# Filler matmuls that keep the tensor engine busy between the first layer's output projection and the attention layer

A Trainium2 kernel in raw Bass, reviewed for correctness before it was run.

## The reference

~~~python
import math
import jax, jax.numpy as jnp
from jax import lax
import numpy as np
D_MODEL = 2048
BATCH = 1
SEQ = 256
DEPTH = 2
GRID_W = 64
CTX_LEN = 256
N_MIXERS = 2
EPS = 1e-6
GLA_HEADS = 4
GLA_KEY_DIM = D_MODEL // 2
GLA_VAL_DIM = D_MODEL
GLA_DK = GLA_KEY_DIM // GLA_HEADS
GLA_DV = GLA_VAL_DIM // GLA_HEADS
GLA_GATE_RANK = 16
GLA_GATE_NORM = 16.0
GLA_CHUNK = 64
GLA_IN_DIM = 2 * GLA_KEY_DIM + 2 * GLA_VAL_DIM
DIFF_HEAD_DIM = 128
DIFF_HEADS = D_MODEL // (2 * DIFF_HEAD_DIM)
DIFF_VAL_DIM = 2 * DIFF_HEAD_DIM
DIFF_WIDTH = DIFF_HEADS * DIFF_VAL_DIM
DIFF_IN_DIM = 4 * DIFF_WIDTH
Q_BLOCK = 128
ROPE_BASE = 10000.0
kernel_name = "hybrid_gla_diffattn_prefix_dit"
def rmsnorm(x, w):
    xf = x.astype(jnp.float32)
    y = xf * lax.rsqrt(jnp.mean(xf * xf, axis=-1, keepdims=True) + EPS)
    return (y * w.astype(jnp.float32)).astype(x.dtype)
def adaln(cond, w, b):
    m = jax.nn.silu(cond) @ w + b
    return jnp.split(m, 3, axis=-1)
def axial_rope_tables(n_tokens):
    rows_n = n_tokens // GRID_W
    row = jnp.repeat(jnp.arange(rows_n), GRID_W).astype(jnp.float32)
    col = jnp.tile(jnp.arange(GRID_W), rows_n).astype(jnp.float32)
    half = DIFF_HEAD_DIM // 2
    inv_freq = ROPE_BASE ** (-jnp.arange(0, half, 2, dtype=jnp.float32) / half)
    ang_r = row[:, None] * inv_freq
    ang_c = col[:, None] * inv_freq
    ang = jnp.concatenate([ang_r, ang_r, ang_c, ang_c], axis=-1)
    return jnp.cos(ang), jnp.sin(ang)
def apply_axial_rope(t, cos, sin):
    q4 = DIFF_HEAD_DIM // 4
    x1, x2, x3, x4 = t[..., :q4], t[..., q4:2 * q4], t[..., 2 * q4:3 * q4], t[..., 3 * q4:]
    rot = jnp.concatenate([-x2, x1, -x4, x3], axis=-1)
    cb = cos[None, :, None, None, :]
    sb = sin[None, :, None, None, :]
    return (t * cb + rot * sb).astype(t.dtype)
def gla_scan(q, k, v, log_a, s0):
    b_, t_, h_, _ = q.shape
    dv = v.shape[-1]
    n = t_ // GLA_CHUNK
    def chunks(t):
        return t.astype(jnp.float32).reshape(b_, n, GLA_CHUNK, h_, t.shape[-1]).transpose(1, 0, 3, 2, 4)
    lower = jnp.tril(jnp.ones((GLA_CHUNK, GLA_CHUNK), dtype=bool))
    def step(S, inp):
        qc, kc, vc, ac = inp
        bcum = jnp.cumsum(ac, axis=-2)
        o_inter = jnp.einsum('bhid,bhde->bhie', qc * jnp.exp(bcum), S)
        rel = bcum[:, :, :, None, :] - bcum[:, :, None, :, :]
        decay = jnp.exp(jnp.where(lower[:, :, None], rel, -jnp.inf))
        scores = jnp.einsum('bhid,bhjd,bhijd->bhij', qc, kc, decay)
        o_intra = jnp.einsum('bhij,bhje->bhie', scores, vc)
        b_last = bcum[:, :, -1:, :]
        S_new = jnp.exp(b_last[:, :, 0, :])[..., None] * S + jnp.einsum(
            'bhjd,bhje->bhde', kc * jnp.exp(b_last - bcum), vc)
        return S_new, o_inter + o_intra
    s_fin, o = lax.scan(step, s0, (chunks(q), chunks(k), chunks(v), chunks(log_a)))
    o = o.transpose(1, 0, 3, 2, 4).reshape(b_, t_, h_, dv)
    return o, s_fin
def gla_bidir(q, k, v, la_f, la_b, s0_f, s0_b):
    o_f, s_f = gla_scan(q, k, v, la_f, s0_f)
    fl = lambda t: jnp.flip(t, axis=1)
    o_b, s_b = gla_scan(fl(q), fl(k), fl(v), fl(la_b), s0_b)
    return o_f + fl(o_b), s_f, s_b
def gla_mixer(h, hc, w_in, gate_a1, gate_a2, gate_b, gn_w, w_out, need_ctx):
    def project(t):
        bt, tt = t.shape[:2]
        p = t @ w_in
        q, k, v, g = jnp.split(p, [GLA_KEY_DIM, 2 * GLA_KEY_DIM, 2 * GLA_KEY_DIM + GLA_VAL_DIM], axis=-1)
        q = q.reshape(bt, tt, GLA_HEADS, GLA_DK) * (GLA_DK ** -0.5)
        k = k.reshape(bt, tt, GLA_HEADS, GLA_DK)
        v = v.reshape(bt, tt, GLA_HEADS, GLA_DV)
        tf = t.astype(jnp.float32)
        las = [(jax.nn.log_sigmoid((tf @ gate_a1[d]) @ gate_a2[d] + gate_b[d]) / GLA_GATE_NORM
                ).reshape(bt, tt, GLA_HEADS, GLA_DK) for d in range(2)]
        return q, k, v, g, las[0], las[1]
    def finish(o, g):
        bt, tt = o.shape[:2]
        o = rmsnorm(o, gn_w).reshape(bt, tt, GLA_VAL_DIM).astype(g.dtype)
        return (o * jax.nn.silu(g)) @ w_out
    b_ = h.shape[0]
    zeros = jnp.zeros((b_, GLA_HEADS, GLA_DK, GLA_DV), jnp.float32)
    qc, kc, vc, gc, lafc, labc = project(hc)
    o_c, s_f, s_b = gla_bidir(qc, kc, vc, lafc, labc, zeros, zeros)
    q, k, v, g, laf, lab = project(h)
    o, _, _ = gla_bidir(q, k, v, laf, lab, s_f, s_b)
    y = finish(o, g)
    yc = finish(o_c, gc) if need_ctx else None
    return y, yc
def diff_attend(qb, k_all, v_all, lam):
    s = jnp.einsum('bqhmd,bkhmd->bhmqk', qb, k_all) * (DIFF_HEAD_DIM ** -0.5)
    p = jax.nn.softmax(s, axis=-1)
    a = p[:, :, 0] - lam * p[:, :, 1]
    return jnp.einsum('bhqk,bkhe->bqhe', a, v_all)
def diff_mixer(h, hc, w_in, qn_w, kn_w, lam_v, subln_w, w_out, lambda_init, cos, sin, need_ctx):
    def project(t):
        bt, tt = t.shape[:2]
        q, k, v, g = jnp.split(t @ w_in, 4, axis=-1)
        q = rmsnorm(q.reshape(bt, tt, DIFF_HEADS, 2, DIFF_HEAD_DIM), qn_w)
        k = rmsnorm(k.reshape(bt, tt, DIFF_HEADS, 2, DIFF_HEAD_DIM), kn_w)
        v = v.reshape(bt, tt, DIFF_HEADS, DIFF_VAL_DIM)
        return q, k, v, g
    lv = lam_v.astype(jnp.float32)
    lam = jnp.exp(jnp.sum(lv[0] * lv[1])) - jnp.exp(jnp.sum(lv[2] * lv[3])) + lambda_init
    q, k, v, g = project(h)
    q = apply_axial_rope(q, cos, sin)
    k = apply_axial_rope(k, cos, sin)
    qc, kc, vc, gc = project(hc)
    f32 = jnp.float32
    k_all = jnp.concatenate([k, kc], axis=1).astype(f32)
    v_all = jnp.concatenate([v, vc], axis=1).astype(f32)
    b_, s_ = h.shape[:2]
    nblk = s_ // Q_BLOCK
    q_blocks = q.astype(f32).reshape(b_, nblk, Q_BLOCK, DIFF_HEADS, 2, DIFF_HEAD_DIM).transpose(1, 0, 2, 3, 4, 5)
    o = lax.map(lambda qb: diff_attend(qb, k_all, v_all, lam), q_blocks)
    o = o.transpose(1, 0, 2, 3, 4).reshape(b_, s_, DIFF_HEADS, DIFF_VAL_DIM)
    def finish(o, g):
        bt, tt = o.shape[:2]
        o = (rmsnorm(o, subln_w) * (1.0 - lambda_init)).reshape(bt, tt, DIFF_WIDTH).astype(g.dtype)
        return (o * jax.nn.silu(g)) @ w_out
    y = finish(o, g)
    yc = None
    if need_ctx:
        o_c = diff_attend(qc.astype(f32), kc.astype(f32), vc.astype(f32), lam)
        yc = finish(o_c, gc)
    return y, yc
def setup_inputs(seed: int = 0) -> dict:
    key = jax.random.key(seed)
    ks = jax.random.split(key, 24)
    n_a = (DEPTH + N_MIXERS - 1) // N_MIXERS
    n_b = DEPTH // N_MIXERS
    nrm = jax.random.normal
    f32 = jnp.float32
    D = D_MODEL
    return {
        "x": nrm(ks[0], (BATCH, SEQ, D), f32),
        "c": nrm(ks[1], (BATCH, D), f32),
        "ctx": nrm(ks[2], (BATCH, CTX_LEN, D), f32),
        "c_ctx": nrm(ks[3], (D,), f32),
        "norm_w": 1.0 + 0.02 * nrm(ks[4], (DEPTH, D), f32),
        "ada_w": nrm(ks[5], (DEPTH, D, 3 * D), f32) * D ** -0.5,
        "ada_b": 0.02 * nrm(ks[6], (DEPTH, 3 * D), f32),
        "gla_w_in": nrm(ks[7], (n_a, D, GLA_IN_DIM), f32) * D ** -0.5,
        "gla_gate_a1": nrm(ks[8], (n_a, 2, D, GLA_GATE_RANK), f32) * D ** -0.5,
        "gla_gate_a2": nrm(ks[9], (n_a, 2, GLA_GATE_RANK, GLA_KEY_DIM), f32) * GLA_GATE_RANK ** -0.5,
        "gla_gate_b": 0.1 * nrm(ks[10], (n_a, 2, GLA_KEY_DIM), f32),
        "gla_gn_w": 1.0 + 0.02 * nrm(ks[11], (n_a, GLA_DV), f32),
        "gla_w_out": nrm(ks[12], (n_a, GLA_VAL_DIM, D), f32) * GLA_VAL_DIM ** -0.5,
        "diff_w_in": nrm(ks[13], (n_b, D, DIFF_IN_DIM), f32) * D ** -0.5,
        "diff_qn_w": 1.0 + 0.02 * nrm(ks[14], (n_b, 2, DIFF_HEAD_DIM), f32),
        "diff_kn_w": 1.0 + 0.02 * nrm(ks[15], (n_b, 2, DIFF_HEAD_DIM), f32),
        "diff_lam": 0.1 * nrm(ks[16], (n_b, 4, DIFF_HEAD_DIM), f32),
        "diff_subln_w": 1.0 + 0.02 * nrm(ks[17], (n_b, DIFF_VAL_DIM), f32),
        "diff_w_out": nrm(ks[18], (n_b, DIFF_WIDTH, D), f32) * DIFF_WIDTH ** -0.5,
    }
def reference(x, c, ctx, c_ctx, norm_w, ada_w, ada_b,
              gla_w_in, gla_gate_a1, gla_gate_a2, gla_gate_b, gla_gn_w, gla_w_out,
              diff_w_in, diff_qn_w, diff_kn_w, diff_lam, diff_subln_w, diff_w_out):
    cos, sin = axial_rope_tables(x.shape[1])
    for i in range(DEPTH):
        last = i == DEPTH - 1
        j = i // N_MIXERS
        shift, scale, gate = adaln(c, ada_w[i], ada_b[i])
        shift_c, scale_c, gate_c = adaln(c_ctx, ada_w[i], ada_b[i])
        h = rmsnorm(x, norm_w[i]) * (1.0 + scale[:, None]) + shift[:, None]
        hc = rmsnorm(ctx, norm_w[i]) * (1.0 + scale_c) + shift_c
        if i % N_MIXERS == 0:
            y, yc = gla_mixer(h, hc, gla_w_in[j], gla_gate_a1[j], gla_gate_a2[j], gla_gate_b[j],
                              gla_gn_w[j], gla_w_out[j], not last)
        else:
            lambda_init = 0.8 - 0.6 * math.exp(-0.3 * i)
            y, yc = diff_mixer(h, hc, diff_w_in[j], diff_qn_w[j], diff_kn_w[j], diff_lam[j],
                               diff_subln_w[j], diff_w_out[j], lambda_init, cos, sin, not last)
        x = x + gate[:, None] * y
        if not last:
            ctx = ctx + gate_c * yc
    return x
_drawn_inputs = setup_inputs
def setup_inputs(seed=0):
    import zlib
    import numpy as np
    out = dict(_drawn_inputs(seed))
    spreads = {}
    factors = {'norm_w': 3.164,
     'gla_gn_w': 5.721,
     'diff_qn_w': 8.0,
     'diff_kn_w': 8.0,
     'diff_subln_w': 8.0}
    for name, (base, spread) in spreads.items():
        noise = np.random.default_rng([zlib.crc32(name.encode()), seed]).standard_normal(out[name].shape)
        drawn = base * np.exp(spread * noise) if base else spread * noise
        out[name] = __import__('jax').numpy.asarray(drawn.astype(out[name].dtype))
    for name, factor in factors.items():
        out[name] = (out[name] * factor).astype(out[name].dtype)
    return out
~~~

## The kernel before

This version passed the check below.

Parts that the change does not touch are left out, as marked.

~~~python
import math
from contextlib import ExitStack
import numpy as np
import concourse.bass as bass
from concourse import mybir
F32 = mybir.dt.float32
F32R = mybir.dt.float32r
I32 = mybir.dt.int32
ACT = mybir.ActivationFunctionType
ALU = mybir.AluOpType
AX = mybir.AxisListType
P = 128
D = 2048
NT = 4
TOK = NT * P
X0, X1, C0, C1 = range(NT)
NK = D // P
CW = 512
PAIRS = NK // 2
RING = 4
EPS = 1e-6
GRID_W = 64
ROPE_BASE = 10000.0
G_HEADS, G_DK, G_DV, G_RANK = 4, 256, 512, 16
G_NORM = 16.0
HALF = 64
A_HEADS, A_D, A_DV = 8, 128, 256
LAMBDA_INIT = 0.8 - 0.6 * math.exp(-0.3)
OUT0 = 3 * G_HEADS
DIFF = OUT0 + 4
OUT1 = DIFF + 2 * A_HEADS
CHUNKS = OUT1 + 4
QUADS = 32
HALF_COLS = D // 2
HALVES = 8
WEIGHS = HALVES * NK
GATE0, SHIFT1, SCALE1, GATE1 = range(4)
def weigh_places():
# ... lines 39 to 54 left out
    for h in range(1, A_HEADS - 1):
        c = DIFF + 2 * h
        at_ += [(c, 1, 1), (c, 7, 2), (c + 1, 0, 2), (c + 1, 1, 1)]
    return at_
def weigh_table():
    table = []
    for c, p, n in weigh_places():
        at_ = c * PAIRS + p
        for _ in range(n):
            m = len(table)
            if m < WEIGHS and not (m and m % NK == 0 and at_ < table[-1] + 2) and (m < 6 * NK or c > DIFF):
                table.append(at_)
    assert len(table) == WEIGHS and table[6 * NK - 1] <= (OUT0 + 3) * PAIRS + 6
    return table
WEIGH_AT = weigh_table()
SUM_AT = [WEIGH_AT[NK * i + NK - 1] - 2 for i in range(HALVES)]
SUM_OUT = [n + 4 for n in SUM_AT]
COLUMNS_AT = {SUM_AT[3] + 4: 5, SUM_AT[5] + 2: 6}
BY_ACT = (2 * SHIFT1, 2 * SCALE1)
# ... lines 74 to 80 left out
ACT_TILES = (9, 11, 13, 15)
def pieces(c):
    return 2 if c < OUT0 and c % 3 == 0 or DIFF <= c < OUT1 else 1
def landed(c, p):
    return 16 * (2 * sum(pieces(i) for i in range(c)) + pieces(c) * (p // RING + 1))
# ... lines 86 to 94 left out
def kv_freed(h, b):
    return DIFF + h + ((h + 1) // 2 if b < 2 else h // 2)
def qg_freed(h):
    return DIFF + h + 1 + h // 2
BANKS1 = DIFF + 3 * A_HEADS // 2
V_C, V_CCTX, V_NORM, V_GATEB, V_GN, V_LAM, V_SUB, V_ROWS = 0, 16, 32, 64, 80, 84, 88, 90
class Steps:
# ... lines 102 to 108 left out
def build(nc, io, out):
    with ExitStack() as ctx:
        def sb(name, shape, dt=F32):
            return ctx.enter_context(nc.sbuf_tensor(name, shape, dt))
        def sem(name):
            return ctx.enter_context(nc.semaphore(name))
# ... lines 115 to 124 left out
        work = sb("work", [P, 10752])
        ident = sb("ident_sb", [P, P])
        ones = sb("ones", [P, P])
        mask1 = sb("mask1_sb", [P, P], I32)
# ... lines 129 to 135 left out
        mod = sb("mod", [P, 4, NK, 2])
        d1m = sb("d1m", [P, NT, P])
        d2m = sb("d2m", [P, NT, P])
        g_tot = sb("g_tot", [P, NT])
# ... lines 140 to 201 left out
        bank = [ctx.enter_context(nc.psum_tensor(f"bank{i}", [P, CW], F32)) for i in range(8)]
# ... lines 203 to 228 left out
        acc_ok = sem("acc_ok")
        freed = [sem(f"freed{i}") for i in range(NT)]
        sq_ok = sem("sq_ok")
        mean_ok = sem("mean_ok")
# ... lines 233 to 258 left out
        gate_dram = nc.dram_tensor("gate_dram", (2, 2, D), F32, kind="Internal").ap()
# ... lines 260 to 283 left out
        CONSTS = 3 * 16 + 5
        @block.sync
        def _(sp):
# ... lines 287 to 290 left out
            ):
                sp.dma_start(dst, src).then_inc(vec_in, 16)
            sp.dma_start(ident[:], io["ident"]).then_inc(ident_in, 16)
            sp.sem_inc(w_split, RING)
            sp.sem_inc(pair_done, RING)
# ... lines 296 to 379 left out
            def attention_head(h, following):
                c = h * 2 + DIFF
                q_and_g = side_by_side(wd, h * A_DV, h * A_DV + 3 * D)
                load_chunk(c, k_and_v(h), q_and_g)
# ... lines 384 to 415 left out
        def _(pool):
            pool.memset(ones[:], 1.0).then_inc(const_in, 1)
            pool.memset(d1m[:], 0.0).then_inc(const_in, 1)
            pool.memset(d2m[:], 0.0).then_inc(const_in, 1)
            pool.memset(silu_p[:, :, 2:32], 0.0).then_inc(const_in, 1)
            pool.memset(gate_sums[:], 0.0).then_inc(const_in, 1)
        @block.scalar
        def _(act):
# ... lines 424 to 519 left out
            def gla_head(h, first):
# ... lines 521 to 540 left out
                for t in range(NT):
                    if t == NT - 1:
                        act.wait_ge(pair_done, c * PAIRS + (2 * PAIRS + RING))
                    else:
                        act.wait_ge(acc_ok, h * 9 + (3 + t + 1))
                    act.activation(v_sb[:, t], bank[t][:], ACT.Copy).then_inc(freed[t], 1)
                splits(c + 2, range(3, 5))
                decays(h, 2)
# ... lines 549 to 557 left out
                for t in range(NT):
                    if t == NT - 1:
                        act.wait_ge(pair_done, c * PAIRS + (3 * PAIRS + RING))
                    else:
                        act.wait_ge(acc_ok, c * 3 + (6 + t + 1))
                    act.activation(silu_g[:, t], bank[t][:], ACT.Silu).then_inc(freed[t], 1)
                log_and_exp()
                for t in range(NT):
# ... lines 566 to 570 left out
                rsqrt(h + 2, NT)
            gla_head(0, True)
            for h in range(1, G_HEADS):
                gla_head(h, False)
# ... lines 575 to 624 left out
            for j in range(1, 4):
# ... lines 626 to 629 left out
                x1_columns_out(range(4 * j - 4, 4 * j))
            splits(DIFF, range(2))
            splits(DIFF, range(2, 4))
            slice_squares(3)
            rsqrt(G_HEADS + 2, NT)
            for k in range(NK):
# ... lines 636 to 640 left out
                if k >= 4 and k % 2 == 0 and k < 12:
                    split(DIFF, k // 2 + 2)
            def softmax(h, parts=range(4)):
                for i in parts:
# ... lines 645 to 647 left out
            BATCH = G_HEADS + 2
# ... lines 649 to 656 left out
            def attention_head(h, before):
                c = h * 2 + DIFF
                if before:
                    splits(c, range(4, 7))
# ... lines 661 to 674 left out
                for t in range(2):
                    act.wait_ge(freed[2 * (h % 2) + t], qg_freed(h) + 1)
                if h == 0:
                    act.wait_ge(rope_ok, 1)
# ... lines 679 to 689 left out
            for h in range(1, A_HEADS):
                attention_head(h, True)
                if h == A_HEADS - 2:
                    act.wait_ge(half_out, HALVES)
# ... lines 694 to 723 left out
        def _(pe):
            def startup_quads(first, last):
                for n in range(first, last):
# ... lines 727 to 733 left out
                    for j in range(4):
                        last = pe.matmul(bank[6 + q % 2][32 * j:32 * j + 32, :], silu_p[:, 2 * i + j // 2, :],
                                         quad_slot[slot][:, j, :], start=(i == 0), stop=(i == 7), skip_group_check=True)
                    last.then_inc(ada_used, 1)
            def startup_sum(q):
                pe.wait_ge(row_ok, q + 1)
                for n in range(4):
                    last = pe.matmul(bank[6 + q % 2][:, 4 * n:4 * n + 4], ada_rows[:, n * P:(n + 1) * P], sel[:, 0:4],
                                     start=(n == 0), stop=True, skip_group_check=True)
                last.then_inc(mod_sum, 1)
            def half_sums(i):
# ... lines 745 to 751 left out
                for m in range(2 if i < 2 * GATE1 else 1):
                    for b in range(2):
                        row = 32 * (2 * m + b)
                        last = pe.matmul(bank[7][row:row + 32, :], sel[:, 13 - i % 2:45 - i % 2],
                                         ada_acc[:, m, b * CW:(b + 1) * CW], start=True, stop=True,
                                         skip_group_check=True)
                last.then_inc(half_sum, 1)
            def column_sum(sums):
                pe.wait_ge(half_out, 2 * sums - 6)
                pe.wait_ge(u_ok, NT * G_HEADS)
                for n in range(4):
                    last = pe.matmul(bank[7][:, 8 * n:8 * n + 8], ada_rows[:, n * P:(n + 1) * P], sel[:, 4:12],
                                     start=(n == 0), stop=True, skip_group_check=True)
                last.then_inc(mod_sum, 1)
            def background(c, p):
# ... lines 767 to 772 left out
            ALL = tuple((t, t) for t in range(NT))
            def project_pair(c, p, tiles, rows_stationary, frees=None, acts=None, halves=range(2)):
                pe.wait_ge(w_split, c * PAIRS + (p + 1 + RING))
                for j in halves:
# ... lines 777 to 779 left out
                    for t, b in tiles:
                        if k == 0 and frees is not None:
                            pe.wait_ge(freed[b], frees(b))
                        x = slice(t * P, (t + 1) * P)
                        if rows_stationary:
# ... lines 785 to 801 left out
            pe.wait_ge(ident_in, 16)
            pe.transpose(bank[4][:, 0:V_ROWS], vec1[0:V_ROWS, :], ident[0:V_ROWS, 0:V_ROWS]).then_inc(cols_t, 1)
            pe.transpose(bank[5][:, 0:96], vec2[0:96, :], ident[0:96, 0:96]).then_inc(cols_t, 1)
            def lambda_sums():
                pe.wait_ge(lam_pr_ok, 1)
                pe.matmul(bank[7][:, 0:2], ones[:], lam_pr, start=True, stop=True).then_inc(lam_t, 1)
            def inverse_rms_row():
                pe.wait_ge(rs_diag, 1)
                pe.wait_ge(*moved(10))
                pe.matmul(bank[4][:], ones[:], ada_rows[:], start=True, stop=True).then_inc(rs_row_t, 1)
            def row_transposes(k0):
                for k in range(k0, k0 + 4):
                    if k > 5:
                        pe.wait_ge(*moved(k - 6))
                    for t in range(NT):
                        last = pe.transpose(bank[k % 6][:, t * P:(t + 1) * P], u[:, t, k * P:(k + 1) * P], ident[:])
                    last.then_inc(xt_ok, 1)
            def gate_weight_transposes():
                pe.wait_ge(a1_in, 16)
                pe.wait_ge(*moved(11))
                for r in range(G_RANK):
                    last = pe.transpose(bank[5][:, r * 2 * NK:(r + 1) * 2 * NK], a1_raw[:, :, r],
                                        ident[0:2 * NK, 0:2 * NK])
                last.then_inc(a1_t, 1)
            def first_pair(p, halves=range(2)):
# ... lines 827 to 844 left out
            row_transposes(0)
            pe.wait_ge(cols_ok, 2)
            row_transposes(4)
            pe.wait_ge(silu_ok, 2)
            pe.wait_ge(const_in, CONSTS)
            startup_quads(0, 1)
            row_transposes(8)
            startup_quads(1, 2)
            row_transposes(12)
            startup_quads(2, 3)
            lambda_sums()
            inverse_rms_row()
            startup_quads(3, 5)
            gate_weight_transposes()
            startup_quads(5, 9)
            startup_sum(0)
            for q in range(2):
                n = 8 * (q + 1)
                startup_quads(n + 1, n + 2)
                first_pair(2 * q)
                startup_quads(n + 2, n + 5)
                first_pair(2 * q + 1)
                gate_columns(q)
                startup_quads(n + 5, n + 9)
                startup_sum(q + 1)
            startup_quads(25, 26)
            first_pair(4)
            startup_quads(26, 29)
            first_pair(5, range(1))
            startup_quads(29, QUADS)
            gate_columns(2, range(8, 11))
            startup_sum(3)
            first_pair(5, range(1, 2))
            gate_columns(2, range(11, 12))
            first_pair(6)
            first_pair(7)
            gate_columns(3)
            def gate_logits(h):
                pe.wait_ge(a2_in, h * 64 + 64)
                pe.wait_ge(uT0_ok, 4 * h)
                for n in (0, 2, 1, 3):
                    rows = slice(2 * G_RANK, 4 * G_RANK) if n < 2 else slice(0, 2 * G_RANK)
                    if n == 3:
                        pe.wait_ge(logit_out, h * 4 + 1)
                    elif n == 0:
                        pe.wait_ge(u_ok, h * NT)
                    pe.matmul(bank[4 + n % 3][:], a2[rows, (n % 2) * P:(n % 2 + 1) * P], zT[rows],
                              start=True, stop=True).then_inc(logit_ok, 1)
            def score(out_, k_part, q_part, start=False):
                return pe.matmul(out_, k_part, q_part, start=start, stop=True, skip_group_check=True)
            DIAG = {X0: (6, 0), X1: (6, 384), C0: (4, 256), C1: (5, 384)}
            def tok(v, t, n=P, at_=0):
                return v[:, t * P + at_:t * P + at_ + n]
            def unit_scores(h, n):
                pe.wait_ge(til_ok, h * 4 + (n + 1))
                if n == 0:
                    pe.wait_ge(half_out, sum(at_ < (3 * h + 1) * PAIRS + 5 for at_ in SUM_AT))
                back, first = n < 2, n == 0
                score(bank[4][:, 0:256], tok(kb, C0), qB if back else qA, first)
                score(bank[5][:, 0:256], tok(kb, C1), qA if back else qB, first)
                if back:
                    score(bank[6][:, 256:384], tok(kb, X1), tok(qh, X0), first)
                    score(bank[5][:, 256:384], tok(kb, C1), tok(qh, C0))
                else:
                    score(bank[6][:, 128:256], tok(kb, X0), tok(qh, X1))
                    score(bank[4][:, 384:512], tok(kb, C0), tok(qh, C1))
                for t in range(NT):
                    b, at_ = DIAG[t]
                    low, high = slice(0, HALF), slice(HALF, P)
                    if back:
                        score(bank[b][high, at_:at_ + HALF], k1[:, t], q1[:, t])
                        col = 256 + t * HALF
                        clears = first and t == 0
                        score(bank[7][low, col:col + HALF], tok(k2, t, HALF), tok(q2, t, HALF), clears)
                        last = score(bank[7][high, col:col + HALF], tok(k2, t, HALF, HALF), tok(q2, t, HALF, HALF),
                                     clears)
                    else:
                        score(bank[b][low, at_ + HALF:at_ + P], k1[:, t], q1[:, t])
                        score(bank[b][low, at_:at_ + HALF], tok(k2, t, HALF), tok(q2, t, HALF))
                        last = score(bank[b][high, at_ + HALF:at_ + P], tok(k2, t, HALF, HALF),
                                     tok(q2, t, HALF, HALF))
                last.then_inc(unit_done, 1)
            READ = {X0: ((C0, 0, 0), (C1, 1, 0), (X0, 2, 0), (X1, 2, 256)),
                    X1: ((C0, 0, 128), (C1, 1, 128), (X0, 2, 128), (X1, 2, 384)),
                    C0: ((C0, 0, 256), (C1, 1, 256)),
                    C1: ((C0, 0, 384), (C1, 1, 384))}
            def head_outputs(h):
                pe.wait_ge(at_ok, h + 1)
                pe.wait_ge(d2_ok, h + 1)
                pe.wait_ge(half_out, sum(at_ < (3 * h + 3) * PAIRS for at_ in SUM_AT))
                for t in range(NT):
                    for i, (kt, b, col) in enumerate(READ[t]):
                        last = pe.matmul(bank[4 + t][:], at[:, b, col:col + P], v_sb[:, kt, :],
                                         start=(i == 0), stop=(i == len(READ[t]) - 1))
                    last.then_inc(o_ok, 1)
            def head_transposes(h, tiles=range(4)):
                pe.wait_ge(u_ok, NT * (h + 1))
                for i in tiles:
                    if i == 3:
                        if h < G_HEADS - 1:
                            pe.wait_ge(uT0_ok, 4 * h + 1)
                        else:
                            pe.wait_ge(acts_ok, NK + 13)
                    for t in range(NT):
                        last = pe.transpose(bank[4 + i % 3][:, t * P:(t + 1) * P], o_sb[:, t, i * P:(i + 1) * P], ident[:])
                    last.then_inc(ut0_t, 1)
            def gla_head(h):
                c = h * 3
                if h > 0:
                    pe.wait_ge(d2_ok, h)
                    project(c, lambda t: c, False, after=lambda p: head_transposes(h - 1, {4: range(3), 5: range(3, 4)}[p]) if p in (4, 5) else None)
                gate_logits(h)
                project(c + 1, lambda t: c + 1, True,
                        after=lambda p: unit_scores(h, 0) if p == 5 else None)
                def after(p):
                    if p in (0, 3, 6):
                        unit_scores(h, {0: 1, 3: 2, 6: 3}[p])
                project(c + 2, lambda t: c + 2, True, after=after)
                head_outputs(h)
            for h in range(G_HEADS):
                gla_head(h)
            def between_out0(p):
                if p == 3:
                    pe.wait_ge(u_ok, NT * G_HEADS)
                    head_transposes(G_HEADS - 1, range(3))
                elif p == 4:
                    head_transposes(G_HEADS - 1, range(3, 4))
            project(OUT0, lambda t: OUT0, True, acts=NK, after=between_out0)
            def x1_transposes(ks):
                for k in ks:
                    pe.wait_ge(x1_ok, 4 * (k // 4) + 4)
                    if k % 4 == 3:
                        pe.wait_ge(x1T_ok, k - 2)
                    else:
                        pe.wait_ge(x1T_ok, k // 4 * 4)
                    if k == 14:
                        pe.wait_ge(ada_taken, 6)
                    for t in range(NT):
                        last = pe.transpose(x1_bank(k)[:, t * P:(t + 1) * P], u[:, t, k * P:(k + 1) * P], ident[:])
                    last.then_inc(x1t_t, 1)
            def later_out0(j):
                c = OUT0 + j
                def after(p):
                    if p == 3:
                        x1_transposes(range(4 * j - 4, 4 * j - 1))
                    elif p == 4:
                        x1_transposes((4 * j - 1,))
                project(c, lambda t: c, True, after=after)
            for j in range(1, 4):
                later_out0(j)
            x1_transposes((12, 13, 14))
            pe.wait_ge(rs1_diag, 1)
            pe.matmul(bank[6][:], ones[:], diag1.rearrange("p t i -> p (t i)"), start=True, stop=True).then_inc(rs1_row_t, 1)
            def key_transposes(h):
                pe.wait_ge(k_ok, h + 1)
                pe.wait_ge(u1T_ok, h)
                for m in range(2):
                    for t in range(NT):
                        last = pe.transpose(bank[4 + m][:, t * P:(t + 1) * P], k_n[:, t, m * P:(m + 1) * P], ident[:])
                    last.then_inc(kt_t, 1)
            def query_transposes(h):
                pe.wait_ge(q_ok, h + 1)
                for m in range(2):
                    for t in range(2):
                        last = pe.transpose(bank[6][:, (2 * m + t) * P:(2 * m + t + 1) * P],
                                            q_t[:, t, m * P:(m + 1) * P], ident[:])
                last.then_inc(qt_t, 1)
            def attention_scores(h):
                pe.wait_ge(qT_ok, h + 1)
                pe.wait_ge(kT_ok, h * 2 + 2)
                pe.wait_ge(half_out, sum(at_ < (DIFF + 2 * h + 2) * PAIRS + 2 for at_ in SUM_AT))
                for i in range(4):
                    t, m = i // 2, i % 2
                    pe.matmul(bank[4 + i][:], qT[:, m, t * P:(t + 1) * P], kT[:, m, :], start=True, stop=True)\
                        .then_inc(s_ok, 1)
            def weight_transposes(h):
                pe.wait_ge(a_ok, h * 2 + 2)
                for b in range(2):
                    for kt in (2 * b, 2 * b + 1):
                        for t in range(2):
                            at_ = (kt % 2) * 256 + t * P
                            last = pe.transpose(bank[4 + b][:, at_:at_ + P], probs[:, t, 0, kt * P:(kt + 1) * P], ident[:])
                    last.then_inc(at_t, 1)
            def attention_outputs(h):
                pe.wait_ge(aT_ok, h * 2 + 2)
                for t in range(2):
                    for kt in range(NT):
                        last = pe.matmul(bank[6][:, t * A_DV:(t + 1) * A_DV], aT[:, kt, t * P:(t + 1) * P],
                                         kv[:, kt, A_DV:CW], start=(kt == 0), stop=(kt == NT - 1))
                last.then_inc(pv_ok, 1)
            def output_transposes(h):
                pe.wait_ge(u_ok, NT * G_HEADS + 2 * h + 2)
                for j in range(2):
                    for t in range(2):
                        last = pe.transpose(bank[5][:, (2 * j + t) * P:(2 * j + t + 1) * P],
                                            o1[:, t, j * P:(j + 1) * P], ident[:])
                last.then_inc(ut_t, 1)
            def attention_head(h, behind):
                c = h * 2 + DIFF
                project(c, lambda b: kv_freed(h, b), True, tuple((t, t) for t in kv_order(h)),
                        acts=2 * NK if h == 0 else None,
                        after=lambda p: behind[p](h - 1) if p in behind else None)
                def second(p):
                    if h > 0 and p == 1:
                        output_transposes(h - 1)
                project(c + 1, lambda b: qg_freed(h), True, tuple((t, 2 * (h % 2) + t) for t in range(2)), after=second)
            attention_head(0, {0: lambda h: x1_transposes((15,))})
            for h in range(1, A_HEADS):
                attention_head(h, {0: key_transposes, 1: query_transposes, 2: attention_scores,
                                   5: weight_transposes, 6: attention_outputs})
            def output_pair(s):
                j, kp = out1_pair(s)
                c, p = OUT1 + s // PAIRS, s % PAIRS
                pe.wait_ge(w_split, c * PAIRS + (p + 1 + RING))
                for e in range(2):
                    k, wh, wl = 2 * kp + e, w_hi[:, p % RING, e], w_lo[:, p % RING, e]
                    if j < 2:
                        pe.wait_ge(acts_ok, 3 * NK + k + 1 if j == 0 else 4 * NK if kp == 7 else 3 * NK + 14)
                    for t in range(2):
                        b = 2 * (j % 2) + t
                        if k == 0:
                            pe.wait_ge(freed[b], BANKS1 + j // 2)
                        x = slice(t * P, (t + 1) * P)
                        for i, (a, w) in enumerate(((hi[:, k, x], wl), (hi[:, k, x], wh), (lo[:, k, x], wh))):
                            last = pe.matmul(bank[b][:], a, w, start=(k == 0 and i == 0), stop=(k == NK - 1 and i == 2))
                        if k == NK - 1 and t == 0:
                            last.then_inc(acc_ok, 1)
                last.then_inc(pair_done, 1)
            behind_last = {1: key_transposes, 3: query_transposes, 4: attention_scores, 9: weight_transposes,
                           10: attention_outputs, 13: output_transposes}
            for s in range(4 * PAIRS):
                output_pair(s)
                if s in behind_last:
                    behind_last[s](A_HEADS - 1)
        @block.vector
        def _(dve):
            st = Steps(dve, dve_step)
            def complete(n, c, t, tiles=NT):
                if t == tiles - 1:
                    dve.wait_ge(pair_done, c * PAIRS + (PAIRS + RING))
                else:
                    dve.wait_ge(acc_ok, n + (t + 1))
            def low(c, p):
                dve.wait_ge(w_hi_ok, c * PAIRS + (p + 1))
                dve.tensor_tensor(w_lo[:, p % RING], raw[:, p % RING], w_hi[:, p % RING].bitcast(F32), ALU.subtract)\
                    .then_inc(w_split, 1)
                at_ = c * PAIRS + p
                for i in range(HALVES):
                    if SUM_OUT[i] == at_ and i not in BY_ACT:
                        add_half(i)
                for m in range(WEIGHS):
                    if WEIGH_AT[m] == at_:
                        weigh(m)
            def weigh(m):
                i, k = m // NK, m % NK
                if m == 0:
                    dve.wait_ge(ada_used, QUADS)
                elif k == 0:
                    dve.wait_ge(half_sum, i)
                dve.wait_ge(tile_in[m % 2], 16 * (m // 2 + 1))
                if m > 0:
                    dve.wait_ge(weighed, m)
                for cond in range(2 if i < 2 * GATE1 else 1):
                    by, acc = silu_p[:, k, cond:cond + 1], ada_acc[:, cond]
                    if k == 0:
                        last = dve.tensor_scalar(acc, ada_tile[:, m % 2], by, None, ALU.mult)
                    else:
                        last = dve.scalar_tensor_tensor(acc, ada_tile[:, m % 2], by, acc, ALU.mult, ALU.add)
                last.then_inc(weighed, 1)
            def add_half(i):
                dve.wait_ge(half_sum, i + 1)
                if 2 * SHIFT1 <= i < 2 * GATE1:
                    dve.wait_ge(half_out, i)
                    dve.tensor_tensor(ada_rows[:], ada_rows[:], bank[7][:], ALU.add).then_inc(half_out, 1)
                else:
                    dve.wait_ge(gate_b_in, 8 * 16 * (1 if i < 2 else 2))
                    rows = slice(0, P if i < 2 else P // 2)
                    dve.tensor_tensor(gate_sums[rows], gate_sums[rows], bank[7][rows], ALU.add).then_inc(half_out, 1)
            def lows(c, ps):
                for p in ps:
                    low(c, p)
            def newton(width, done=None):
                v, r, s = (stat[:, i, 0:width] for i in (1, 2, 3))
                st.step(dve.tensor_tensor(s, r, r, ALU.mult))
                st.wait()
                st.step(dve.tensor_tensor(s, s, v, ALU.mult))
                st.wait()
                st.step(dve.tensor_scalar(s, s, -0.5, 1.5, ALU.mult, ALU.add))
                st.wait()
                refined = dve.tensor_tensor(r, r, s, ALU.mult)
                if done is not None:
                    refined.then_inc(done, 1)
                    dve.wait_ge(done, 1)
                else:
                    st.step(refined)
                    st.wait()
            def mean_squares(width, count):
                dve.tensor_scalar(stat[:, 1, 0:width], stat[:, 0, 0:width], 1.0 / count, EPS, ALU.mult, ALU.add)\
                    .then_inc(mean_ok, 1)
            def inverse_rms(n, width, count, done=None):
                mean_squares(width, count)
                dve.wait_ge(rs_ok, n)
                newton(width, done)
            dve.wait_ge(cols_t, 1)
# ... lines 1149 to 1210 left out
            newton(NT)
            dve.tensor_tensor(ada_rows[:].rearrange("p (t i) -> p t i", t=NT), ident[:].unsqueeze(1).broadcast_to([P, NT, P]),
                              stat[:, 2, 0:NT].unsqueeze(2).broadcast_to([P, NT, P]), ALU.mult).then_inc(rs_diag, 1)
            columns_out(range(10, NK, 2))
# ... lines 1215 to 1261 left out
            DIAG = {X0: (2, 0), X1: (2, 384), C0: (0, 256), C1: (1, 384)}
# ... lines 1263 to 1271 left out
            def gla_head(h, first):
# ... lines 1273 to 1276 left out
                for t in range(NT):
                    complete(h * 9, c, t)
                    if t < 2:
                        dve.tensor_scalar(qkT[:, t], bank[t][:], G_DK ** -0.5, None, ALU.mult).then_inc(freed[t], 1)
                    else:
                        dve.tensor_copy(qkT[:, t], bank[t][:]).then_inc(freed[t], 1)
                if first:
                    dve.wait_ge(z_ok, 1)
# ... lines 1285 to 1332 left out
                for t in range(NT):
                    b, col = DIAG[t]
                    last = dve.copy_predicated(d1m[:, t, :], mask1[:], bank[4 + b][:, col:col + P])
                st.step(last)
                dve.tensor_copy(at[:, 0, 384:512], bank[4][:, 384:512])
# ... lines 1338 to 1340 left out
                for t in range(NT):
                    b, col = DIAG[t]
                    last = dve.tensor_tensor(at[:, b, col:col + P], d1m[:, t, :], d2m[:, t, :], ALU.add)
                last.then_inc(at_ok, 1)
                low(c + 3, 3)
                dve.wait_ge(sq_ok, h * NT + 2 * NT)
                inverse_rms(h + 2, NT, G_DV)
                for t in range(NT):
                    dve.scalar_tensor_tensor(o_sb[:, t], bank[4 + t][:], stat[:, 2, t:t + 1],
                                             silu_g[:, t], ALU.mult, ALU.mult).then_inc(u_ok, 1)
            gla_head(0, True)
            for h in range(1, G_HEADS):
                gla_head(h, False)
# ... lines 1354 to 1360 left out
            def after_layer0(j):
# ... lines 1362 to 1371 left out
                for t in range(NT):
                    x1 = u[:, t, bass.ds(j * CW, CW)]
                    complete(j * 3 + 3 * OUT0, c, t)
                    dve.tensor_tensor(y_part[:, t % 2], bank[t][:], gate_row[:, t // 2], ALU.mult).then_inc(freed[t], 1)
                    dve.wait_ge(freed[t], c + 1)
                    dve.tensor_tensor(x1, y_part[:, t % 2], x1, ALU.add).then_inc(x1_ok, 1)
                if j < 3:
# ... lines 1379 to 1385 left out
            inverse_rms(G_HEADS + 2, NT, D)
            dve.tensor_tensor(diag1, ident[:].unsqueeze(1).broadcast_to([P, NT, P]),
                              stat[:, 2, 0:NT].unsqueeze(2).broadcast_to([P, NT, P]), ALU.mult).then_inc(rs1_diag, 1)
            def scaled1(k):
# ... lines 1390 to 1395 left out
            def remainder1(k):
# ... lines 1397 to 1401 left out
                last.then_inc(acts_ok, 1)
            low(DIFF, 3)
            dve.wait_ge(rs1_row_t, 1)
            for k in range(NK):
# ... lines 1406 to 1408 left out
                if k in (5, 7, 9, 11):
                    low(DIFF, (k + 3) // 2)
            remainder1(NK - 1)
            def swapped(dst, src, tab):
# ... lines 1413 to 1440 left out
            BATCH = G_HEADS + 2
            def keys(h):
                c = h * 2 + DIFF
                for i, t in enumerate(kv_order(h)):
                    complete(h * 4 + 3 * DIFF, c, i)
                    dve.tensor_copy(kv[:, t], bank[t][:]).then_inc(freed[t], 1)
                low(c + 1, 3)
                if h == 0:
                    rope_tables()
                dve.wait_ge(freed[t], kv_freed(h, t) + 1)
                k_raw = kv[:, :, 0:256]
                squares(k_t, k_raw, 8)
# ... lines 1453 to 1475 left out
            def queries(h):
                c = h * 2 + (DIFF + 1)
                if h > 0:
                    outputs_out(h - 1)
# ... lines 1480 to 1488 left out
                for t in range(2):
                    complete(h * 4 + (3 * DIFF + 3), c, t, 2)
                    b = 2 * (h % 2) + t
                    dve.tensor_copy(qg[:, t], bank[b][:]).then_inc(freed[b], 1)
                dve.wait_ge(freed[b], qg_freed(h) + 1)
                q_raw = qg[:, :, 0:256]
                squares(q_t, q_raw, 4)
# ... lines 1496 to 1542 left out
            def attend(h):
                c = h * 2 + (DIFF + 2)
                low(c, 4)
                keys_out(h)
# ... lines 1547 to 1556 left out
                gated(h)
            lows(DIFF + 1, range(0, 3))
            keys(0)
            queries(0)
# ... lines 1561 to 1589 left out
            def result(j):
                if j >= 2:
                    dve.wait_ge(y_out[j % 2], 32)
                for t in range(2):
                    y, b = yrow[:, 2 * (j % 2) + t], 2 * (j % 2) + t
                    if t == 0:
                        dve.wait_ge(acc_ok, j + (3 * DIFF + 4 * A_HEADS + 1))
                    else:
                        dve.wait_ge(pair_done, OUT1 * PAIRS + (OUT1_DONE[j] + RING))
                    dve.tensor_tensor(y, bank[b][:], gate1[:, j * CW:(j + 1) * CW], ALU.mult).then_inc(freed[b], 1)
                    dve.wait_ge(freed[b], BANKS1 + j // 2 + 1)
                    dve.tensor_tensor(y, y, u[:, t, j * CW:(j + 1) * CW], ALU.add).then_inc(y_ok, 1)
            lows(OUT1 + 2, range(0, 3))
# ... lines 1603 to 1611 left out
INPUTS = ("x", "c", "ctx", "c_ctx", "norm_w", "ada_w", "ada_b", "gla_w_in", "gla_gate_a1", "gla_gate_a2",
          "gla_gate_b", "gla_gn_w", "gla_w_out", "diff_w_in", "diff_qn_w", "diff_kn_w", "diff_lam",
          "diff_subln_w", "diff_w_out")
def constants():
    n = 2 * P
    row = np.repeat(np.arange(n // GRID_W), GRID_W).astype(np.float32)
    col = np.tile(np.arange(GRID_W), n // GRID_W).astype(np.float32)
# ... lines 1619 to 1621 left out
    sign = np.tile(np.repeat(np.float32([-1, 1]), A_D // 4), 2)
# ... lines 1623 to 1626 left out
    return {
        "cos": np.tile(np.cos(ang), (1, 2)).astype(np.float32),
        "sin": np.tile(np.sin(ang) * sign, (1, 2)).astype(np.float32),
        "ident": np.eye(P, dtype=np.float32),
        "sel": np.concatenate([two * (part[:, None] % 2 == np.arange(4)[None, :] // 2),
                               (part[:, None] == 2 * m_of + j_of % 2) * (row == j_of // 2),
# ... lines 1633 to 1636 left out
def kernel(**inputs):
# ... lines 1638 to 1641 left out
    for name, a in list((n, inputs[n]) for n in INPUTS) + list(constants().items()):
        a = np.ascontiguousarray(a)
        arrays[f"in_{name}"] = a
        io[name] = nc.dram_tensor(f"in_{name}", a.shape, mybir.dt.from_np(a.dtype), kind="ExternalInput").ap()
    out = nc.dram_tensor("result", (1, 2 * P, D), F32, kind="ExternalOutput").ap()
# ... lines 1647 to 1649 left out
~~~

## The change

Between the last output chunk of layer 0 and the first attention projection, the tensor engine has little work and waits on the other engines. The change adds `keep_going(b, n)`, which issues `n` identity matmuls over `d1m` into a PSUM bank whose contents are not needed, so that the array's clock stays at its full rate. Three go to bank 6 before the last x1 transposes, two to bank 6 before the inverse-rms row, and three to bank 3 once that bank has been freed. The results are never read, because the next real matmul in each bank starts with `start=True`.

~~~diff
--- before.py
+++ after.py
@@ -991,11 +991,18 @@
                         x1_transposes((4 * j - 1,))
                 project(c, lambda t: c, True, after=after)
             for j in range(1, 4):
                 later_out0(j)
+            def keep_going(b, n):
+                for _ in range(n):
+                    pe.matmul(bank[b][:], ident[:], d1m[:].rearrange("p t i -> p (t i)"), start=True, stop=True)
+            keep_going(6, 3)
             x1_transposes((12, 13, 14))
+            keep_going(6, 2)
             pe.wait_ge(rs1_diag, 1)
             pe.matmul(bank[6][:], ones[:], diag1.rearrange("p t i -> p (t i)"), start=True, stop=True).then_inc(rs1_row_t, 1)
+            pe.wait_ge(freed[3], DIFF)
+            keep_going(3, 3)
             def key_transposes(h):
                 pe.wait_ge(k_ok, h + 1)
                 pe.wait_ge(u1T_ok, h)
                 for m in range(2):
~~~

## The check

The check is the build for the chip, then a run in the instruction-level simulator with its race detector on. The run must end, and the outputs must be finite and agree with the reference within bounds. The ways it can end:

A. it passes
B. a data race: two accesses to the same memory (SBUF, PSUM or DRAM) that nothing orders, a PSUM bank conflict among them
C. a semaphore race: a wait that different increments can meet, or an increment or clear that is not ordered with a wait and can change what the wait sees
D. deadlock or hang: instructions wait on each other for ever, whether the build finds the cycle, the simulator stops, or the run times out
E. NaN or inf turns up in an output or on the way
F. wrong values: finite, but they differ from the reference by more than the check allows
G. a read of memory that was never written or still holds another tile's data, or an access out of bounds
H. the build refuses the kernel: no space, an operand or instruction that the hardware rules do not allow, or a check of the builder such as low-precision accumulation
I. the chip stops the program with an error

## The review, before the run

The new code reads `ident` and `d1m` and writes banks 6 and 3. It adds one wait and no increments, so every existing semaphore count stands.

**Bank 3, `keep_going(3, 3)`: safe.** The line before it is `pe.wait_ge(freed[3], DIFF)`. Chunks 0 to 15 each free bank 3 once, so 16 means OUT0+3 has been read. `kv_freed(0, 3)` is also 16, the value the next projection needs. The vector engine makes that increment in `after_layer0(3)`, before `rs1_diag`, which the tensor engine has already awaited, so there is no new cycle. The attention projection then overwrites bank 3 in tensor-engine order.

**Bank 6, `keep_going(6, 2)`: safe.** It follows `x1_transposes((12, 13, 14))`. For k = 12 that executes `pe.wait_ge(x1T_ok, k // 4 * 4)`, which is 12, so transposes 0 to 11 have all been read out. The `ada_taken` wait at k = 14 shows that this transpose uses bank 7. The rs1 row already took bank 6 at this point without waiting for 14. That row matmul overwrites the filler and alone increments `rs1_row_t`.

**Bank 6, `keep_going(6, 3)`: doubtful.** It stands before the wait for 12.
- In `later_out0(3)`, p == 3 issues transposes 8, 9 and 10 into three different banks after `x1T_ok >= 8`.
- p == 4 issues transpose 11 after `x1T_ok >= k - 2`, which is 9. So 11 reuses the bank of 8.
- Banks 0 to 3 hold the projection and bank 7 the adaLN sums, so the three banks are 4, 5 and 6.
- Bank 6 therefore holds 9, 10 or 11 (10 if the order is 4, 5, 6). Nothing in the transposes' own waits tells the tensor engine that any of these was read.

The reader is the scalar engine, in `x1_columns_out(range(4 * j - 4, 4 * j))`.

Could another wait cover it? Pairs 5 to 7 of OUT0+3 wait on `w_split`, which goes through the vector engine's `low` to the scalar engine's splits. `x1_columns_out` is the last statement of its loop body, and the next statement is `splits(DIFF, range(2))`. All splits of OUT0+3 therefore precede the reads of 8 to 11, and the pair 7 wait proves nothing about those reads. The `freed` waits apply only at k == 0.

One route remains. `column_sum(6)` runs at `SUM_AT[5] + 2` and waits for `half_out >= 6`, which the vector engine raises at `SUM_OUT[5]`, two positions past the last weigh of half 5. The assert allows that weigh up to (OUT0 + 3) * 8 + 6 = 126. Only at exactly 126 is `SUM_OUT[5]` 128, that is `low(DIFF, 0)`, which waits for a split after `x1_columns_out`. That would order the read by accident. At 125 or less the increment comes from OUT0+3 or earlier and orders nothing. The full table is not shown.

In time, about three pairs of matmuls separate transpose 11 from the filler, so the scalar engine has probably finished. That would hide wrong values but is not an order. The Trainium skill's PSUM page adds that a matmul write meeting another engine's read in one bank and quadrant is a collision, not a stall.

**`d1m` as an operand.** It was set to zero at the start, then written by `copy_predicated`. The last write precedes `at_ok`, and `head_outputs(3)` waited for `at_ok >= 4`. It is finite and fully written. `diag1` is a view whose storage is not shown. If it lay in `d1m`, the first two fillers would also race with its write, but nothing shown says so.

**Shapes and dtypes.** A 128x128 fp32 stationary operand with 512 fp32 columns fills one bank, as the rs1 row matmul does. `start` and `stop` are both set.

**Values.** No filler result is read if the order holds.

Least trust: `keep_going(6, 3)`, which needs `pe.wait_ge(x1T_ok, 12)` in front of it.

A 23%, B 70%, C 1%, D 1%, E 0.5%, F 2%, G 1%, H 1%, I 0.5%

Forecast: B

## The result

The version failed with a data race.

~~~text
PsumBankConflict: PSUM bank conflict (core 0): PE WRITE(bank6) and the earlier Activation READ(bank6) both use PSUM bank 6, partitions 0-31, and nothing orders them: the earlier instruction is Activation instruction #461 and engine PE is only synchronized with Activation instructions through #459. Two engines may not access one 2048-byte PSUM bank within the same 32-partition quadrant at the same time, reads included and whether or not their bytes overlap (here partitions 0-127 on Activation and 0-127 on PE): the bank is one single-ported RAM per partition and the hardware does not arbitrate. On trn2 the NEFF runs to completion and NRT reports TRAINIUM_NC_ERROR_TYPE_PSUM_COLLISION (NRT_EXEC_COMPLETED_WITH_ERR, code 1004), a colliding read can return corrupted data and a colliding Activation or DVE write is mostly dropped; measured for every pairing of a PE write, an Activation read or write and a DVE read or write in one block, clean across quadrants and across banks. Order the two with a semaphore wait, or put them on different banks. (neuron-cc's scheduler fences such pairs, in a pass concourse does not run; Tile serializes the accesses to each PSUM bank.)
Prior Instruction I-2184 : ACT Activation wait:S[x1t_t]>=11 out=[dt.float32@work_set+5120:[[10752, 128], [1, 512]]] in=[dt.float32@bank6_set:[[512, 128], [1, 512]], 0, 1, 0] func=ActivationFunctionType.Copy  update:S[x1T_ok]++1
Current Instruction I-7207 :  PE Matmult out=[dt.float32@bank6_set:[[512, 128], [1, 512]]] in=[dt.float32@d1m_set:[[512, 128], [1, 512]], dt.float32@ident_sb_set:[[128, 128], [1, 128]]] start_tensor_calc=True stop_tensor_calc=True tile_size=(128, 128) tile_position=(0, 0) 
~~~

## The repair

A later version passed the same check. Against the failing version:

~~~diff
--- before.py
+++ after.py
@@ -989,18 +989,19 @@
                         x1_transposes(range(4 * j - 4, 4 * j - 1))
                     elif p == 4:
                         x1_transposes((4 * j - 1,))
                 project(c, lambda t: c, True, after=after)
             for j in range(1, 4):
                 later_out0(j)
             def keep_going(b, n):
                 for _ in range(n):
                     pe.matmul(bank[b][:], ident[:], d1m[:].rearrange("p t i -> p (t i)"), start=True, stop=True)
+            pe.wait_ge(x1T_ok, 12)
             keep_going(6, 3)
             x1_transposes((12, 13, 14))
             keep_going(6, 2)
             pe.wait_ge(rs1_diag, 1)
             pe.matmul(bank[6][:], ones[:], diag1.rearrange("p t i -> p (t i)"), start=True, stop=True).then_inc(rs1_row_t, 1)
             pe.wait_ge(freed[3], DIFF)
             keep_going(3, 3)
             def key_transposes(h):
                 pe.wait_ge(k_ok, h + 1)
~~~

## Why

**The fault.** The first group of fillers writes PSUM bank 6 without waiting for the scalar engine to finish reading it:

`keep_going(6, 3)`
`x1_transposes((12, 13, 14))`

**What is in bank 6.** `x1_transposes` raises `x1t_t` once per k, in order from k = 0. The prior instruction in the message waits for `x1t_t` to reach 11, so it reads the transpose of k = 10. It copies bank 6 into `work` and then adds one to `x1T_ok`.

**What the tensor engine knows at that point.** In `later_out0(3)`:

- The transposes of 8, 9 and 10 each wait for `x1T_ok >= 8`, from `k // 4 * 4`.
- The transpose of 11 waits for `x1T_ok >= 9`, from `k - 2`.

Nine increments cover the copies of k = 0 to 8. The copy of k = 10 raises the count to 11. After `later_out0(3)` the tensor engine goes straight into the fillers with no further wait on `x1T_ok`.

The message agrees: the read is Activation instruction #461, and PE is synchronized only through #459. If the copies of 8, 9 and 10 are consecutive Activation instructions, #459 is the copy of 8, which is what `>= 9` proves. The body of `x1_columns_out` is left out, so that numbering is an inference.

**Why indirect waits do not help.** On the scalar engine, `x1_columns_out(range(4 * j - 4, 4 * j))` ends its loop body, and `splits(DIFF, range(2))` follows it. Waits on splits of OUT0+3 therefore say nothing about these copies. The possible route through `column_sum(6)` did not order them either, since the detector found nothing past #459.

**Why the old kernel was sound here.** The next tensor work was `x1_transposes((12, 13, 14))`. For k = 12 it waits for `x1T_ok >= 12`, before anything new enters these banks. The change put writes ahead of that wait. The second group, `keep_going(6, 2)`, stands behind it, so the flagged matmul belongs to the first group.

**The repair.** One line does all the work: `pe.wait_ge(x1T_ok, 12)` in front of `keep_going(6, 3)`. At 12 the copies of k = 0 to 11 have all completed, the one of k = 10 among them. The increment sits on the reading Activation itself, so it marks the end of the read. This is a real cure: it orders the write after the read.

It adds no new dependency that could close a cycle. The tensor engine would wait for the same count at k = 12 anyway, and between the two places stand only fillers and the `x1_ok` wait, none of which raises a semaphore. The price is that these fillers no longer run while the scalar engine is still copying 8 to 11. They can still run ahead of the `x1_ok` wait.

`keep_going(6, 2)`, the `freed[3]` wait and `keep_going(3, 3)` are unchanged and passed with the repair. They had no part in the fault.

**Not settled.** The message does not show whether the two accesses overlapped in time, only that nothing orders them. Whether the fillers speed the kernel up is not shown. A wait for 11 may also be enough for bank 6, if all increments come from one engine in order (not run).

## On a chip

It can do harm: the Trainium skill's PSUM page states that a TensorE write meeting a ScalarE read in one bank and quadrant raises a collision error and mostly gives the reader wrong data, and a filler that ran before the copy would replace the transposed x1 columns. Whether it happens in a given run depends on whether the scalar engine lags past the projection pairs that stand between, which nothing here measures.

## The review in hindsight

The review named the cause and the letter. The deciding step was to find the last `x1T_ok` wait before the fillers: transpose 11 waits for 9, which covers only the copies up to 8, and from it the review drew "So 11 reuses the bank of 8". It then placed 9, 10 and 11 in three banks and concluded that bank 6 holds one of them, with nothing in the transposes' own waits to show that it was read. Its guess of 10 for the order 4, 5, 6 matches the message's wait for `x1t_t` at 11.

It also looked for cover from other waits. It placed `splits(DIFF, range(2))` after `x1_columns_out` on the scalar engine, which removes the `w_split` route. The route through `column_sum(6)` it left open, since the full table is not shown; the run shows that this route gave no order.

The wait it asked for, `pe.wait_ge(x1T_ok, 12)`, is the line the repair adds. No real flaw is seen in it.

## What to carry to other kernels

A matmul whose result nobody reads is still a PSUM write, so it needs proof that every earlier reader of that bank, in the quadrants that it writes, has finished. When work is inserted in front of an existing instruction, check whether the wait that protected the bank sits inside that instruction, because the inserted work then runs ahead of it. Count the last semaphore value the engine has actually awaited and compare it with the increment made by the bank's last reader, after checking that the increments up to it come in a fixed order. Projection work in between makes a conflict less likely in time but does not order it.
